# SiLU gates of the three branches rewritten from exp and reciprocal to a tanh form, with the factor one half moved into the branch output multiplies

A Trainium2 kernel in raw Bass, reviewed for correctness before it was run.

## The reference

~~~python
import math
import numpy as np
import jax
import jax.numpy as jnp
from jax import lax
D_MODEL = 2048
BATCH = 1
SEQ = 256
DEPTH = 1
N_META = 16
GRID_W = 64
C_HY = 1024
HY_ORDER = 2
HY_EMB = 33
HY_HID = 64
SHORT_K = 3
C_FN = 1024
FN_GROUPS = 4
C_NA = 1024
NA_HEADS = 16
NA_HEAD_DIM = C_NA // NA_HEADS
NA_KH_MAX = 8
NA_KW = 16
NA_QB = 16
NA_KU = 32
N_BRANCH = 3
EPS = 1e-6
NEG_INF = -1e30
SPLIT_SIZES = ((HY_ORDER + 1) * C_HY, C_HY, C_FN, C_FN, 3 * C_NA, C_NA, N_BRANCH * D_MODEL)
N_IN = sum(SPLIT_SIZES)
kernel_name = 'hybrid_hyena_fnet_natten_encoder'
def rmsnorm(x, g):
    xf = x.astype(jnp.float32)
    y = xf * lax.rsqrt(jnp.mean(xf * xf, axis=-1, keepdims=True) + EPS)
    return (y * g.astype(jnp.float32)).astype(x.dtype)
def short_conv(x, w, b):
    L = x.shape[1]
    p = SHORT_K // 2
    xp = jnp.pad(x, ((0, 0), (p, p), (0, 0)))
    y = xp[:, 0:L] * w[0]
    for j in range(1, SHORT_K):
        y = y + xp[:, j:j + L] * w[j]
    return y + b
def hyena_filters(L, w1, b1, w2, b2, w3, b3, w4, freq, decay):
    f32 = jnp.float32
    t = jnp.linspace(0.0, 1.0, L, dtype=f32)[:, None]
    bands = (HY_EMB - 1) // 2
    w = 2.0 * math.pi * jnp.arange(L, dtype=f32)[:, None] / L
    f = jnp.linspace(1e-4, bands - 1, bands, dtype=f32)[None, :]
    z = jnp.concatenate([t, jnp.cos(f * w), -jnp.sin(f * w)], axis=-1)
    fr = freq.astype(f32)
    h = jnp.sin(fr * (z @ w1.astype(f32) + b1.astype(f32)))
    h = jnp.sin(fr * (h @ w2.astype(f32) + b2.astype(f32)))
    h = jnp.sin(fr * (h @ w3.astype(f32) + b3.astype(f32)))
    h = (h @ w4.astype(f32)).reshape(L, HY_ORDER, 2, C_HY)
    h = h * jnp.exp(-t[:, :, None, None] * jnp.abs(decay.astype(f32)))
    hf = h[:, :, 0]
    hb = h[:, :, 1]
    k = jnp.concatenate([hf, jnp.zeros((1, HY_ORDER, C_HY), f32), hb[1:][::-1]], axis=0)
    return jnp.fft.rfft(k, axis=0)
def fftconv(v, kf, skip):
    L = v.shape[1]
    vf = jnp.fft.rfft(v.astype(jnp.float32), n=2 * L, axis=1)
    y = jnp.fft.irfft(vf * kf[None], n=2 * L, axis=1)[:, :L]
    return y + v.astype(jnp.float32) * skip.astype(jnp.float32)
def hyena_mixer(u, x1, x2, kf, skip):
    z = fftconv(u, kf[:, 0], skip[0])
    z = x1.astype(jnp.float32) * z
    z = fftconv(z, kf[:, 1], skip[1])
    z = x2.astype(jnp.float32) * z
    return z.astype(u.dtype)
def fourier_mixer(xb):
    B, L, C = xb.shape
    xg = xb.astype(jnp.float32).reshape(B, L, FN_GROUPS, C // FN_GROUPS)
    y = jnp.fft.fft2(xg, axes=(1, 3), norm='ortho').real
    return y.reshape(B, L, C).astype(xb.dtype)
def na_tables(rows):
    kh = min(NA_KH_MAX, rows)
    rs = np.clip(np.arange(rows) - kh // 2, 0, rows - kh)
    cs = np.clip(np.arange(GRID_W) - NA_KW // 2, 0, GRID_W - NA_KW)
    ncb = GRID_W // NA_QB
    cu = np.clip(np.arange(ncb) * NA_QB - NA_KW // 2, 0, GRID_W - NA_KU)
    col_idx = cu[:, None] + np.arange(NA_KU)[None, :]
    qcol = np.arange(ncb)[:, None] * NA_QB + np.arange(NA_QB)[None, :]
    kcol = col_idx[:, None, :]
    qcs = cs[qcol][:, :, None]
    mask = (kcol >= qcs) & (kcol < qcs + NA_KW)
    dc_idx = np.clip(kcol - qcol[:, :, None] + NA_KW - 1, 0, 2 * NA_KW - 2)
    return kh, rs, col_idx, mask, dc_idx
def neighborhood_attention(q, k, v, rpb, meta_bias):
    B, Lt, _ = q.shape
    n = Lt - N_META
    rows = n // GRID_W
    kh, rs, col_idx, mask, dc_idx = na_tables(rows)
    H, dh = NA_HEADS, NA_HEAD_DIM
    scale = dh ** -0.5
    f32 = jnp.float32
    def heads(t):
        return t.reshape(B, Lt, H, dh).transpose(0, 2, 1, 3)
    qh, kh_, vh = heads(q), heads(k), heads(v)
    q_m, k_m, v_m = qh[:, :, :N_META], kh_[:, :, :N_META], vh[:, :, :N_META]
    def grid(t):
        return t[:, :, N_META:].reshape(B, H, rows, GRID_W, dh)
    q_g, k_g, v_g = grid(qh), grid(kh_), grid(vh)
    mb = meta_bias.astype(f32)
    rpb32 = rpb.astype(f32)
    s_m = jnp.einsum('bhqd,bhmd->bhqm', q_m, k_m).astype(f32) * scale + mb[None, :, None, :]
    o_m = jnp.einsum('bhqm,bhmd->bhqd', jax.nn.softmax(s_m, axis=-1).astype(v.dtype), v_m)
    ncb = GRID_W // NA_QB
    def row(args):
        q_r, r, r0 = args
        kb = lax.dynamic_slice_in_dim(k_g, r0, kh, axis=2)[:, :, :, col_idx]
        vb = lax.dynamic_slice_in_dim(v_g, r0, kh, axis=2)[:, :, :, col_idx]
        qb = q_r.reshape(B, H, ncb, NA_QB, dh)
        s_g = jnp.einsum('bhnqd,bhrnkd->bhnqrk', qb, kb).astype(f32) * scale
        dr = r0 + jnp.arange(kh, dtype=jnp.int32) - r + (NA_KH_MAX - 1)
        bias = jnp.take(rpb32, dr, axis=1)[:, :, dc_idx]
        s_g = s_g + bias.transpose(0, 2, 3, 1, 4)[None]
        s_g = jnp.where(mask[:, :, None, :], s_g, NEG_INF)
        s_x = jnp.einsum('bhnqd,bhmd->bhnqm', qb, k_m).astype(f32) * scale + mb[None, :, None, None, :]
        s = jnp.concatenate([s_g.reshape(B, H, ncb, NA_QB, kh * NA_KU), s_x], axis=-1)
        p = jax.nn.softmax(s, axis=-1).astype(v.dtype)
        p_g = p[..., :kh * NA_KU].reshape(B, H, ncb, NA_QB, kh, NA_KU)
        p_x = p[..., kh * NA_KU:]
        o = jnp.einsum('bhnqrk,bhrnkd->bhnqd', p_g, vb) + jnp.einsum('bhnqm,bhmd->bhnqd', p_x, v_m)
        return o.reshape(B, H, GRID_W, dh)
    o_rows = lax.map(row, (jnp.moveaxis(q_g, 2, 0), jnp.arange(rows, dtype=jnp.int32),
                           jnp.asarray(rs, dtype=jnp.int32)))
    o_g = jnp.moveaxis(o_rows, 0, 2).reshape(B, H, n, dh)
    o = jnp.concatenate([o_m, o_g], axis=2)
    return o.transpose(0, 2, 1, 3).reshape(B, Lt, C_NA)
def mixer_layer(h, norm_g, w_in, conv_w, conv_b, w1, b1, w2, b2, w3, b3, w4, freq, decay, skip,
                rpb, meta_bias, w_a, w_b, w_c, w_out):
    L = h.shape[1]
    xn = rmsnorm(h, norm_g)
    z = xn @ w_in
    idx = [int(i) for i in np.cumsum(SPLIT_SIZES)[:-1]]
    hy_in, hy_gate, fn_in, fn_gate, qkv, na_gate, merge = jnp.split(z, idx, axis=-1)
    hy_in = short_conv(hy_in, conv_w, conv_b)
    u, x1, x2 = jnp.split(hy_in, HY_ORDER + 1, axis=-1)
    kf = hyena_filters(L, w1, b1, w2, b2, w3, b3, w4, freq, decay)
    y_a = hyena_mixer(u, x1, x2, kf, skip) * jax.nn.silu(hy_gate)
    y_b = fourier_mixer(fn_in) * jax.nn.silu(fn_gate)
    q, k, v = jnp.split(qkv, 3, axis=-1)
    y_c = neighborhood_attention(q, k, v, rpb, meta_bias) * jax.nn.silu(na_gate)
    g_a, g_b, g_c = jnp.split(jax.nn.sigmoid(merge), N_BRANCH, axis=-1)
    m = g_a * (y_a @ w_a) + g_b * (y_b @ w_b) + g_c * (y_c @ w_c)
    return h + m @ w_out
def setup_inputs(seed: int = 0) -> dict:
    key = jax.random.key(seed)
    ks = jax.random.split(key, 24)
    def nrm(k, shape, std):
        return std * jax.random.normal(k, shape, jnp.float32)
    L = SEQ + N_META
    decay0 = jnp.linspace(math.log(1e-2) / 1.5, math.log(1e-2) / 0.3, C_HY, dtype=jnp.float32)
    return {
        'x': nrm(ks[0], (BATCH, SEQ, D_MODEL), 1.0),
        'meta_tokens': nrm(ks[1], (N_META, D_MODEL), 1.0),
        'norm_g': 1.0 + nrm(ks[2], (DEPTH, D_MODEL), 0.02),
        'w_in': nrm(ks[3], (DEPTH, D_MODEL, N_IN), D_MODEL ** -0.5),
        'hy_conv_w': nrm(ks[4], (DEPTH, SHORT_K, (HY_ORDER + 1) * C_HY), SHORT_K ** -0.5),
        'hy_conv_b': nrm(ks[5], (DEPTH, (HY_ORDER + 1) * C_HY), 0.02),
        'hy_flt_w1': nrm(ks[6], (DEPTH, HY_EMB, HY_HID), HY_EMB ** -0.5),
        'hy_flt_b1': nrm(ks[7], (DEPTH, HY_HID), 0.1),
        'hy_flt_w2': nrm(ks[8], (DEPTH, HY_HID, HY_HID), HY_HID ** -0.5),
        'hy_flt_b2': nrm(ks[9], (DEPTH, HY_HID), 0.1),
        'hy_flt_w3': nrm(ks[10], (DEPTH, HY_HID, HY_HID), HY_HID ** -0.5),
        'hy_flt_b3': nrm(ks[11], (DEPTH, HY_HID), 0.1),
        'hy_flt_w4': nrm(ks[12], (DEPTH, HY_HID, HY_ORDER * 2 * C_HY), 0.5 * L ** -0.5),
        'hy_flt_freq': 1.0 + nrm(ks[13], (DEPTH, HY_HID), 0.1),
        'hy_decay': jnp.broadcast_to(decay0, (DEPTH, HY_ORDER, 2, C_HY)) + nrm(ks[14], (DEPTH, HY_ORDER, 2, C_HY), 0.1),
        'hy_skip': nrm(ks[15], (DEPTH, HY_ORDER, C_HY), 0.5),
        'na_rpb': nrm(ks[16], (DEPTH, NA_HEADS, 2 * NA_KH_MAX - 1, 2 * NA_KW - 1), 0.1),
        'na_meta_bias': nrm(ks[17], (DEPTH, NA_HEADS, N_META), 0.1),
        'w_branch_a': nrm(ks[18], (DEPTH, C_HY, D_MODEL), C_HY ** -0.5),
        'w_branch_b': nrm(ks[19], (DEPTH, C_FN, D_MODEL), C_FN ** -0.5),
        'w_branch_c': nrm(ks[20], (DEPTH, C_NA, D_MODEL), C_NA ** -0.5),
        'w_out': nrm(ks[21], (DEPTH, D_MODEL, D_MODEL), D_MODEL ** -0.5),
        'final_g': 1.0 + nrm(ks[22], (D_MODEL,), 0.02),
    }
def reference(x, meta_tokens, norm_g, w_in, hy_conv_w, hy_conv_b, hy_flt_w1, hy_flt_b1, hy_flt_w2,
              hy_flt_b2, hy_flt_w3, hy_flt_b3, hy_flt_w4, hy_flt_freq, hy_decay, hy_skip, na_rpb,
              na_meta_bias, w_branch_a, w_branch_b, w_branch_c, w_out, final_g):
    B = x.shape[0]
    meta = jnp.broadcast_to(meta_tokens[None].astype(x.dtype), (B, N_META, D_MODEL))
    h = jnp.concatenate([meta, x], axis=1)
    for i in range(DEPTH):
        h = mixer_layer(h, norm_g[i], w_in[i], hy_conv_w[i], hy_conv_b[i],
                        hy_flt_w1[i], hy_flt_b1[i], hy_flt_w2[i], hy_flt_b2[i], hy_flt_w3[i], hy_flt_b3[i],
                        hy_flt_w4[i], hy_flt_freq[i], hy_decay[i], hy_skip[i],
                        na_rpb[i], na_meta_bias[i], w_branch_a[i], w_branch_b[i], w_branch_c[i], w_out[i])
    return rmsnorm(h, final_g)[:, N_META:]
_drawn_inputs = setup_inputs
def setup_inputs(seed=0):
    import zlib
    import numpy as np
    out = dict(_drawn_inputs(seed))
    spreads = {}
    factors = {'norm_g': 4.802,
     'hy_conv_b': 3.776,
     'na_rpb': 50.936,
     'na_meta_bias': 173.157,
     'final_g': 22.656}
    for name, (base, spread) in spreads.items():
        noise = np.random.default_rng([zlib.crc32(name.encode()), seed]).standard_normal(out[name].shape)
        drawn = base * np.exp(spread * noise) if base else spread * noise
        out[name] = jnp.asarray(drawn.astype(out[name].dtype))
    for name, factor in factors.items():
        out[name] = (out[name] * factor).astype(out[name].dtype)
    return out
~~~

## The kernel before

This version passed the check below.

Parts that the change does not touch are left out, as marked.

~~~python
from contextlib import ExitStack
import math
import numpy as np
import concourse.bass as bass
from concourse import mybir
F32 = mybir.dt.float32
F32R = mybir.dt.float32r
ALU = mybir.AluOpType
ACT = mybir.ActivationFunctionType
D = 2048
L = 272
NM = 16
NG = L - NM
C = 1024
CC = 256
CH = C // CC
KT = D // 128
EPS = 1e-6
GRID_W = 64
KW = 16
HEADS = 16
HC = HEADS // CH
RPB_R, RPB_C = 15, 31
HID, EMB = 64, 33
FFT_N = 2 * L
TOK = [(NM, 128), (NM + 128, 128), (0, NM)]
BLOCKS = [("u", 0, L), ("q", 6 * C, NG), ("k", 7 * C, L), ("v", 8 * C, L), ("x1", C, L), ("x2", 2 * C, NG + 2),
          ("hgate", 3 * C, NG), ("fin", 4 * C, L), ("ngate", 9 * C, NG), ("fgate", 5 * C, NG)]
NBLK = len(BLOCKS)
S1 = 2 * NBLK
W2 = CH * S1
JB = D // CC
S2 = 18
W3 = W2 + JB // 2 * S2
NW = W3 + 2 * JB
NCONST = 4
FK = CC // 2 + 1
STACK = 64 + NM
BRANCHES = (0, 2, 1)
FORDER = (0, 2, 1)
TWO_PI = 2.0 * math.pi
MAGIC = 1.5 * 2.0 ** 23
BT = NM + 6 * GRID_W + NM
RPB_W = 5 * RPB_C + GRID_W
CLAMP = 3.1415925
def constants():
# ... lines 47 to 54 left out
    def slab(*parts):
# ... lines 56 to 58 left out
        return out
    lag = pos[:, None] * om[None, :]
    half = (pos[:, None] + 0.5) * om[None, :]
    filt = np.stack([rows(np.cos(lag)), rows(-np.sin(lag))], axis=2)
    sym = np.stack([rows(np.cos(half)), rows(-np.sin(half))], axis=2)
    ch = np.arange(CC, dtype=np.float64)
    ang = TWO_PI * ((ch[:, None] * ch[None, :FK]) % CC) / CC
    fsin = np.sin(ang)
    fsin[:, [0, FK - 1]] = 0.0
    fch = np.concatenate([np.cos(ang), fsin], axis=1).reshape(2, 128, 2 * FK).transpose(1, 0, 2)
    angl = TWO_PI * ((pos[:, None] * pos[None, NM:]) % L) / L
    norm = 1.0 / math.sqrt(L * CC)
    ftok = np.stack([rows(np.cos(angl) * norm), rows(-np.sin(angl) * norm)], axis=2)
    tables = np.stack([slab(filt), slab(sym), slab(fch, rows(np.sin(angl) * norm)), slab(ftok)])
    f32 = np.float32
    t = np.linspace(0.0, 1.0, L, dtype=f32)[:, None]
    bands = (EMB - 1) // 2
    w = f32(TWO_PI) * np.arange(L, dtype=f32)[:, None] / f32(L)
    f = np.linspace(1e-4, bands - 1, bands, dtype=f32)[None, :]
    z = np.concatenate([t, np.cos(f * w), -np.sin(f * w)], axis=-1).astype(f32)
    negt = np.zeros((128, 3), f32)
# ... lines 80 to 82 left out
    cs = np.clip(col - KW // 2, 0, GRID_W - KW)
    seen = (col[None, :] >= cs[:, None]) & (col[None, :] < cs[:, None] + KW)
    mask = np.where(seen, 0.0, -1e30).astype(f32)
    mask = mask[::-1]
    return tables, np.ascontiguousarray(z.T), negt, np.concatenate([mask, mask]), np.eye(128, dtype=f32)
def build(nc, x, meta, w_stream, tables, zT, negt_in, mask_in, ident_in, params_in, mlp_in, w1, w2, w3, w4,
          decay, rpb, mbias, final_g, out):
    kg_dram = nc.dram_tensor("kspec_grid", [CH, 2, 128, 2 * 2 * CC], F32, kind="Internal").ap()
    km_dram = nc.dram_tensor("kspec_meta", [CH, 2, NM, 2 * CC], F32, kind="Internal").ap()
    y_dram = nc.dram_tensor("branch_y", [3, 128, 2 * CH, NG], F32, kind="Internal").ap()
# ... lines 93 to 147 left out
    o = place("o", [128, 2, NG])
    gate = place("gate", [128, 2, NG])
    gexp = place("gexp", [128, 2, NG])
    prod = place("prod", [128, 3, 2, CC])
    sco = place("sco", [128, 2, L])
    ystage = place("ystage", [128, 2, NG])
    rows_t = place("rows_t", [128, HC, RPB_W])
    meta_t = place("meta_t", [128, HC * NM])
# ... lines 156 to 195 left out
    CW, CB, SK, NGC = 0, 72, 96, 112
    with ExitStack() as ctx:
        ps = ctx.enter_context(nc.psum_tensor("ps", [128, 8, 512], F32))
        def sem(name):
            return ctx.enter_context(nc.semaphore(name))
# ... lines 201 to 257 left out
        n2_mm = sem("n2_mm")
        ya_done = sem("ya_done")
        yb_done = sem("yb_done")
        yc_done = sem("yc_done")
        y_written = sem("y_written")
        k_landed = sem("k_landed")
# ... lines 264 to 287 left out
        SMALL = 10
# ... lines 289 to 323 left out
        def _(pool):
# ... lines 325 to 394 left out
            def make_bias(c):
                pool.wait_ge(b_landed, (c + 1) * 48)
                for hh in range(HC):
# ... lines 398 to 400 left out
                    msk = mask[:, :].rearrange("p (a k) -> p a k", a=1).broadcast_to([128, 6, GRID_W])
                    nc.gpsimd.tensor_tensor(grid, toeplitz, msk, ALU.add)
                for lo in (0, NM + 6 * GRID_W):
                    last = nc.gpsimd.tensor_copy(bias_t[:, :, lo:lo + NM], meta_t[:, :].rearrange("p (h m) -> p h m", h=HC))
# ... lines 405 to 413 left out
            def store_y(c, branch, done):
                pool.wait_ge(done, c + 1)
                pool.dma_start(y_dram[branch, :, bass.ds(c * 2, 2), :], ystage[:, :, :]).then_inc(y_written, 16)
            load_spectrum(0, 0)
            load_bias_rows(0)
# ... lines 419 to 422 left out
            for c in range(1, CH):
                pool.wait_ge(b_ready, c)
                load_bias_rows(c)
                second_order(c - 1)
                store_y(c - 1, 0, ya_done)
                store_y(c - 1, 2, yc_done)
                pool.wait_ge(smax_done, c * HC)
                make_bias(c)
                pool.wait_ge(y_full, c * 6)
                load_spectrum(c, 0)
                store_y(c - 1, 1, yb_done)
            second_order(CH - 1)
            store_y(CH - 1, 0, ya_done)
            pool.wait_ge(inv_mm, 2 * CH)
            load_y(0, 0, 48 * CH - 16)
            store_y(CH - 1, 2, yc_done)
            pool.wait_ge(n1_mm, 3 * CH)
            load_y(1, 2, 48 * CH)
            store_y(CH - 1, 1, yb_done)
            pool.wait_ge(n2_mm, CH)
            load_y(2, 1, 48 * CH + 16)
# ... lines 444 to 454 left out
        def _(pe):
# ... lines 456 to 604 left out
            for c in range(CH):
                for t in range(S1):
# ... lines 607 to 663 left out
                    if t == 16:
                        pe.wait_ge(proj_read, c * NBLK + 10)
                        pe.wait_ge(ya_done, c + 1)
                        fnet_channels(0, 4)
                        fnet_channels(1, 5)
# ... lines 669 to 674 left out
            for i in range(JB // 2):
                for t in range(S2):
# ... lines 677 to 679 left out
                    if part == 0:
# ... lines 681 to 683 left out
                        if m == 1:
                            pe.wait_ge(yb_done, CH)
                    if part == 2:
                        pe.wait_ge(br_read, i * 6 + (m + 1))
# ... lines 688 to 721 left out
        def _(act):
            A = nc.scalar.activation
# ... lines 724 to 754 left out
            act.wait_ge(x_rstd, 1)
            A(xin[:, 1, :], xin[:, 1, :], ACT.Copy, scale=stat[:, 13:14]).then_inc(x1_scaled, 1)
            split_const(0, flat4(filt_hi), 6 * L)
            def magnitudes(c, par):
# ... lines 759 to 761 left out
            for k in range(KT):
                if k == 4:
                    sine(2)
                act.wait_ge(xt_mm, k + 1)
                ins = A(xn_hi[:, k, :], ps[:, k % 4, 0:L], ACT.Copy, scale=params[:, NGC + k:NGC + k + 1])
                ins.then_inc(xt_hi, 1)
            def envelope(c, j, par):
# ... lines 769 to 772 left out
                if c or j > 1:
                    act.wait_ge(h4_read, c * 3 + j)
                A(envel[0:n, (par + j) % 2, :, :, :], absd[0:n, par, :, :, :], ACT.Exp, scale=negt[0:n, t:t + 1]).then_inc(env_done, 1)
            def sd_high(c, j):
                t = FORDER[j]
# ... lines 778 to 785 left out
            def store_spectra(c, es):
                act.wait_ge(k_written, 16 + 32 * c)
                for e in es:
# ... lines 789 to 791 left out
                    A(dst, ps[0:TOK[f][1], e, :].rearrange("p (o n) -> p o n", o=2), ACT.Copy,
                      scale=2.0 / FFT_N).then_inc(k_evac, 1)
            def split_first(w):
                act.wait_ge(w_landed[w], 32)
                A(w_hi[:, w, :, :].rearrange("p k n -> p (k n)"), raw[:, w, :], ACT.Copy).then_inc(hi_done, 1)
            act.wait_ge(xt_mm, KT)
            magnitudes(0, 0)
            envelope(0, 0, 0)
            envelope(0, 1, 0)
            for c in range(CH):
                sd_high(c, 0)
                if c:
                    store_spectra(c - 1, (0, 1, 2))
                envelope(c, 2, c % 2)
                if c:
                    store_spectra(c - 1, (3, 4, 5))
                sd_high(c, 1)
                if c == 0:
                    split_const(1, flat4(sym_hi), 6 * L)
                if c == 1:
                    act.wait_ge(w_landed[2], 16)
                    A(fch_hi[:, :, :].rearrange("p a n -> p (a n)"), raw[:, 2, 0:4 * FK], ACT.Copy)
                    A(fsin_hi[:, :, :].rearrange("p a n -> p (a n)"), raw[:, 2, 4 * FK:4 * FK + 3 * NG],
                      ACT.Copy).then_inc(hi_done, 1)
                if c == 2:
                    split_const(3, flat4(ftok_hi), 6 * NG)
                if c + 1 < CH:
                    magnitudes(c + 1, (c + 1) % 2)
                    envelope(c + 1, 0, (c + 1) % 2)
                if c == CH - 1:
                    split_first(0)
                sd_high(c, 2)
                if c + 1 < CH:
                    envelope(c + 1, 1, (c + 1) % 2)
            split_first(1)
            store_spectra(CH - 1, range(6))
            def evac(c, name, b):
                bank = 2 * (b % 2)
                act.wait_ge(slab_used, c * S1 + (2 * b + 2))
                src = ps[:, bank:bank + 2, 0:L]
                src16 = ps[:, bank:bank + 2, 0:NG]
                if name in ("u", "x1", "x2"):
                    dst = {"u": u, "x1": x1, "x2": x2}[name]
                    t0 = {"u": 0, "x1": 8, "x2": 16}[name]
                    p0 = L - BLOCKS[b][2]
                    for i in range(2):
                        ins = A(dst[:, i, p0:L], ps[:, bank + i, 0:L - p0], ACT.Identity,
                                bias=params[:, bass.ds(c * 2 + (CB + t0 + i), 1)],
                                scale=params[:, bass.ds(c * 2 + (CW + 24 + t0 + i), 1)])
                elif name == "q":
                    for i in range(2):
                        ins = A(q_hi[:, i, :].rearrange("p (r n) -> p r n", r=4),
                                ps[:, bank + i, 0:NG].rearrange("p (r n) -> p r n", r=4)[:, :, ::-1], ACT.Copy, scale=0.125)
                elif name == "k":
                    A(k_hi[:, :, 0:L], src, ACT.Copy)
                    ins = A(k_hi[:, :, L:L + NM], ps[:, bank:bank + 2, 0:NM], ACT.Copy)
                elif name == "fin":
                    ins = A(fi_hi[:, :, :], src, ACT.Copy)
                else:
                    act.wait_ge(proj_read, c * NBLK + {"hgate": 2, "ngate": 9, "fgate": 11}[name])
                    ins = A(gexp[:, :, :], src16, ACT.Exp, scale=-1.0)
                ins.then_inc(a_ev, 1)
            def turned(n_th, done, dst, bank, ready, w=CC, twin=32):
                act.wait_ge(ready, n_th)
                A(dst[:, 0:2, :], ps[:, bank, :].rearrange("p (t n) -> p t n", t=2), ACT.Copy)
                A(dst[0:NM, 2, :], ps[0:NM, bank + 1, 0:w], ACT.Copy)
                A(dst[twin:twin + NM, 2, :], ps[0:NM, bank + 1, 0:w], ACT.Copy).then_inc(done, 1)
            def spectra(c, fs, order):
                for f in fs:
                    n = TOK[f][1]
                    act.wait_ge(y_full, c * 6 + (3 * order + f + 1))
                    ins = A(y_hi[0:n, f, :, :], prod[0:n, 2, :, :], ACT.Copy)
                    if f == 2:
                        ins = A(y_hi[32:32 + n, f, :, :], prod[0:n, 2, :, :], ACT.Copy)
                    ins.then_inc(yhi_done, 1)
            def soft(c, hh):
                act.wait_ge(smax_done, c * HC + hh + 1)
                for a in range(2):
                    ins = A(sco[:, a, :], sco[:, a, :], ACT.Exp, bias=stat[:, 2 + a:3 + a], accum_out=stat[:, 4 + a:5 + a])
                ins.then_inc(exp_done, 1)
            for c in range(0, CH):
                for t in range(S1):
                    split(slot_main(c, t + 2), t % 2, c * S1 + (t + 2))
                    if t == 1:
                        act.wait_ge(k_written, 16 + 32 * CH)
                        act.wait_ge(zeroed, 1)
                    if t % 2 and BLOCKS[t // 2][0] != "v":
                        evac(c, BLOCKS[t // 2][0], t // 2)
                    if t == 3:
                        turned(c * 3 + 1, t_hi, uT_hi, 4, t_mm)
                    if t == 4:
                        spectra(c, (0, 1), 0)
                    if t == 5:
                        spectra(c, (2,), 0)
                    if t == 6:
                        soft(c, 0)
                    if t in (8, 10, 12, 14):
                        turned(c * HC + (t - 6) // 2, pt_hi, pT_hi, 6, pt_mm, NG, 64)
                    if t == 8:
                        turned(c * 3 + 2, t_hi, vT_hi, 4, t_mm)
                    if t in (9, 11, 13):
                        soft(c, (t - 7) // 2)
                    if t == 11:
                        turned(c * 3 + 3, t_hi, uT_hi, 4, t_mm)
                    if t == 12:
                        spectra(c, (0, 1), 1)
                    if t == 13:
                        spectra(c, (2,), 1)
                    if t == 16:
                        for f in range(2):
                            act.wait_ge(n1_mm, c * 3 + f + 1)
                            A(p2_hi[:, f, :], ps[:, 4 + f, 0:2 * FK], ACT.Copy).then_inc(n1_hi, 1)
                    if t == 17:
                        act.wait_ge(n1_mm, c * 3 + 3)
                        for row in (0, 32):
                            ins = A(p2_hi[row:row + NM, 2, :], ps[0:NM, 4, 0:2 * FK], ACT.Copy)
                        ins.then_inc(n1_hi, 1)
            A(stat[:, 13:14], params[:, 0:1], ACT.Copy).then_inc(gate_done, 2)
            def split_branch(b):
                act.wait_ge(y_landed[b], 16)
# ... lines 912 to 950 left out
            for half in range(2):
                cols = slice(half * D // 2, (half + 1) * D // 2)
                A(hg[:, 1, cols], hg[:, 1, cols], ACT.Copy, scale=stat[:, 7:8]).then_inc(f1_done, 1)
        @block.vector
        def _(dve):
            V = nc.vector
# ... lines 957 to 962 left out
            class turn:
                n = 0
            def link(ins):
                turn.n += 1
                ins.then_inc(dve_link, 1)
                dve.wait_ge(dve_link, turn.n)
            def mlp_layer(layer):
                dve.wait_ge(mlp_mm, layer + 1)
                link(V.tensor_scalar(red[:, 0, :], ps[0:HID, 7, 0:L], mlpw[:, 3 * HID + layer:3 * HID + layer + 1],
                                     mlpw[:, 3 * HID + 3:3 * HID + 4], ALU.add, ALU.mult))
                link(V.tensor_scalar(red[:, 1, :], red[:, 0, :], 1.0 / TWO_PI, MAGIC, ALU.mult, ALU.add))
                link(V.tensor_scalar(red[:, 2, :], red[:, 1, :], -MAGIC, None, ALU.add))
                c1 = float(np.float32(6.28125))
                c2 = float(np.float32(TWO_PI - c1))
                c3 = float(np.float32(TWO_PI - c1 - c2))
                link(V.scalar_tensor_tensor(red[:, 1, :], red[:, 2, :], -c1, red[:, 0, :], ALU.mult, ALU.add))
                link(V.scalar_tensor_tensor(red[:, 3, :], red[:, 2, :], -c2, red[:, 1, :], ALU.mult, ALU.add))
                link(V.scalar_tensor_tensor(red[:, 1, :], red[:, 2, :], -c3, red[:, 3, :], ALU.mult, ALU.add))
                V.tensor_scalar(red[:, 0, :], red[:, 1, :], CLAMP, -CLAMP, ALU.min, ALU.max).then_inc(mlp_red, 1)
            def mean_square():
                dve.wait_ge(x_sq, 3)
                for t, (p, n) in enumerate(TOK):
                    V.tensor_scalar(stat[0:n, 4 + t:5 + t], stat[0:n, t:t + 1], 1.0 / D, EPS, ALU.mult, ALU.add).then_inc(x_var, 1)
            dve.wait_ge(first_landed, 48)
            mlp_layer(0)
# ... lines 988 to 990 left out
            for t, (p, n) in enumerate(TOK):
                last = V.reciprocal(stat[0:n, 12 + t:13 + t], stat[0:n, 8 + t:9 + t])
            last.then_inc(x_rstd, 1)
            dve.wait_ge(x_rstd, 1)
            for t in (0, 2):
                n = TOK[t][1]
                V.tensor_scalar(xin[0:n, t, :], xin[0:n, t, :], stat[0:n, 12 + t:13 + t], None, ALU.mult).then_inc(x_scaled, 1)
            mlp_layer(2)
            dve.wait_ge(small_landed, 32)
            for k in range(KT):
                dve.wait_ge(xt_hi, k + 1)
                ins = V.scalar_tensor_tensor(xn_lo[:, k, :], ps[:, k % 4, 0:L], params[:, NGC + k:NGC + k + 1],
                                             xn_hi[:, k, :].bitcast(F32), ALU.mult, ALU.subtract)
                ins.then_inc(xt_lo, 1)
            V.memset(stat[:, 15:16], 0.0).then_inc(k_evac, 6)
            V.memset(stat[:, 14:15], 0.0).then_inc(h4_read, 1)
            for c in range(CH):
                for j, t in enumerate(FORDER):
                    n = TOK[t][1]
                    nth = c * 3 + j + 1
                    env = envel[0:n, (c + j) % 2, :, :, :]
                    dve.wait_ge(env_done, nth)
                    if t == 2:
                        link(V.memset(env[0:1, :, 1, :], 0.0))
                    dve.wait_ge(h4_mm, nth)
                    V.tensor_tensor(hm[0:n, :, :, :].rearrange("p o d n -> p o (d n)"), ps[0:n, 6:8, :],
                                    env.rearrange("p o d n -> p o (d n)"), ALU.mult).then_inc(h4_read, 1)
                    dve.wait_ge(h4_read, nth + 1)
                    V.tensor_tensor(sd[0:n, 0, :, :], hm[0:n, :, 0, :], hm[0:n, :, 1, :], ALU.add)
                    V.tensor_tensor(sd[0:n, 1, :, :], hm[0:n, :, 0, :], hm[0:n, :, 1, :], ALU.subtract).then_inc(sd_done, 1)
                    dve.wait_ge(sdhi_done, nth)
                    lo = sd_lo[0:n, t, :, :, :] if t < 2 else sd_hi[64:64 + n, t, :, :, :]
                    lo_part(lo, sd[0:n, :, :, :], sd_hi[0:n, t, :, :, :]).then_inc(sdlo_done, 1)
            V.memset(stat[:, 11:12], 0.0).then_inc(proj_read, 2)
            dve.wait_ge(lo_done, NCONST)
            for w in range(2):
                split((w,), w, w)
            def evac(c, name, b):
                bank = 2 * (b % 2)
                src = ps[:, bank:bank + 2, 0:L]
                src16 = ps[:, bank:bank + 2, 0:NG]
                if name == "v":
                    dve.wait_ge(slab_used, c * S1 + (2 * b + 2))
                    V.tensor_copy(v[:, :, :], src).then_inc(proj_read, 1)
                    return
                dve.wait_ge(a_ev, c * (NBLK - 1) + (b + 1 if b < 3 else b))
                if name in ("u", "x1", "x2"):
                    dst = {"u": u, "x1": x1, "x2": x2}[name]
                    t0 = {"u": 0, "x1": 8, "x2": 16}[name]
                    def tap(j, i, to, frm):
                        return V.scalar_tensor_tensor(dst[:, i, to], ps[:, bank + i, frm],
                                                      params[:, bass.ds(c * 2 + (CW + 24 * j + t0 + i), 1)], dst[:, i, to],
                                                      ALU.mult, ALU.add)
                    p0 = L - BLOCKS[b][2]
                    tap(0, 0, slice(p0 + 1, L), slice(0, L - p0 - 1))
                    link(tap(0, 1, slice(p0 + 1, L), slice(0, L - p0 - 1)))
                    tap(2, 0, slice(p0, L - 1), slice(1, L - p0))
                    ins = tap(2, 1, slice(p0, L - 1), slice(1, L - p0))
                elif name == "q":
                    for i in range(2):
                        ins = V.scalar_tensor_tensor(q_lo[:, i, :].rearrange("p (r n) -> p r n", r=4),
                                                     ps[:, bank + i, 0:NG].rearrange("p (r n) -> p r n", r=4)[:, :, ::-1], 0.125,
                                                     q_hi[:, i, :].rearrange("p (r n) -> p r n", r=4).bitcast(F32),
                                                     ALU.mult, ALU.subtract)
                elif name == "k":
                    lo_part(k_lo[:, :, 0:L], src, k_hi[:, :, 0:L])
                    ins = lo_part(k_lo[:, :, L:L + NM], ps[:, bank:bank + 2, 0:NM], k_hi[:, :, L:L + NM])
                elif name == "fin":
                    ins = lo_part(fi_lo[:, :, :], src, fi_hi[:, :, :])
                else:
                    link(V.tensor_scalar(gexp[:, :, :], gexp[:, :, :], 1.0, None, ALU.add))
                    link(V.reciprocal(gexp[:, :, :], gexp[:, :, :]))
                    ins = V.tensor_tensor(gate[:, :, :], src16, gexp[:, :, :], ALU.mult)
                ins.then_inc(proj_read, 1)
            def turned(n_th, hi_ready, done, dst, hi, bank, w=CC, row=64):
                dve.wait_ge(hi_ready, n_th)
                lo_part(dst[:, 0:2, :], ps[:, bank, :].rearrange("p (t n) -> p t n", t=2), hi[:, 0:2, :])
                lo_part(hi[row:row + NM, 2, :], ps[0:NM, bank + 1, 0:w], hi[0:NM, 2, :]).then_inc(done, 1)
            def spectra(c, fs, order):
                for f in fs:
                    n = TOK[f][1]
                    nth = 3 * order + f + 1
                    if f == 0:
                        dve.wait_ge(k_landed, c * 64 + 32 * (order + 1))
                    dve.wait_ge(fwd_mm, c * 6 + nth)
                    bank = ps[0:n, 4 + f % 2, :].rearrange("p (r n) -> p r n", r=2)
                    V.tensor_tensor(prod[0:n, 0, :, :], bank, kspec[0:n, f, :, :], ALU.mult)
                    link(V.tensor_tensor(prod[0:n, 1, :, :], bank, kspec[0:n, f, ::-1, :], ALU.mult))
                    V.tensor_tensor(prod[0:n, 2, 0, :], prod[0:n, 0, 0, :], prod[0:n, 0, 1, :], ALU.subtract)
                    V.tensor_tensor(prod[0:n, 2, 1, :], prod[0:n, 1, 0, :], prod[0:n, 1, 1, :], ALU.add).then_inc(y_full, 1)
                    dve.wait_ge(yhi_done, c * 6 + nth)
                    lo_part(y_lo[0:n, f, :, :] if f < 2 else y_hi[64:64 + n, f, :, :], prod[0:n, 2, :, :],
                            y_hi[0:n, f, :, :]).then_inc(ylo_done, 1)
            def biased(c, hh):
                if hh == 0:
                    dve.wait_ge(b_ready, c + 1)
                dve.wait_ge(s_mm, c * HC + hh + 1)
                V.memset(stat[:, 11:12], 0.0)
                for a in range(2):
                    b0 = NM + 2 * GRID_W if a == 0 else 0
                    ins = V.tensor_tensor_reduce(sco[:, a, :], ps[:, 6 + a, 0:L], bias_t[:, hh, b0:b0 + L], 1.0, -3.0e38,
                                                 ALU.add, ALU.max, stat[:, 6 + a:7 + a])
                link(ins)
                V.tensor_scalar(stat[:, 2:4], stat[:, 6:8], -1.0, None, ALU.mult).then_inc(smax_done, 1)
            def normalized(c, hh):
                dve.wait_ge(exp_done, c * HC + hh + 1)
                link(V.reciprocal(stat[:, 8:10], stat[:, 4:6]))
                for a in range(2):
                    ins = V.tensor_scalar(sco[:, a, :], sco[:, a, :], stat[:, 8 + a:9 + a], None, ALU.mult)
                ins.then_inc(p_done, 1)
            def attended(c, hh):
                r = slice(64 * (hh % 2), 64 * (hh % 2) + 64)
                dve.wait_ge(pv_mm, c * HC + hh + 1)
                V.tensor_copy(o[r, hh // 2, :].rearrange("p (r n) -> p r n", r=4),
                              ps[r, 7, NG:2 * NG].rearrange("p (r n) -> p r n", r=4)[:, :, ::-1]).then_inc(o_done, 1)
            for c in range(0, CH):
                for t in range(S1):
                    if t in (9, 11, 13):
                        biased(c, (t - 7) // 2)
                    split(slot_main(c, t + 2), t % 2, c * S1 + (t + 2))
                    if t in (9, 11, 13):
                        normalized(c, (t - 7) // 2)
                    if t % 2:
                        evac(c, BLOCKS[t // 2][0], t // 2)
                    if t == 3:
                        turned(c * 3 + 1, t_hi, t_lo, uT_lo, uT_hi, 4)
                    if t == 4:
                        spectra(c, (0, 1), 0)
                    if t == 5:
                        spectra(c, (2,), 0)
                    if t == 6:
                        biased(c, 0)
                        normalized(c, 0)
                    if t in (8, 10, 12, 14):
                        turned(c * HC + (t - 6) // 2, pt_hi, pt_lo, pT_lo, pT_hi, 6, NG, 32)
                    if t in (10, 12, 14):
                        attended(c, (t - 10) // 2)
                    if t == 8:
                        turned(c * 3 + 2, t_hi, t_lo, vT_lo, vT_hi, 4)
                    if t == 9:
                        dve.wait_ge(inv_mm, c * 2 + 1)
                        for i in range(2):
                            ins = V.scalar_tensor_tensor(u[:, i, :], u[:, i, :], params[:, bass.ds(c * 2 + (SK + i), 1)],
                                                         ps[:, 4 + i, 0:L], ALU.mult, ALU.add)
                        link(ins)
                        V.tensor_tensor(x1[:, :, :], x1[:, :, :], u[:, :, :], ALU.mult).then_inc(z_done, 1)
                    if t == 11:
                        turned(c * 3 + 3, t_hi, t_lo, uT_lo, uT_hi, 4)
                    if t == 12:
                        spectra(c, (0, 1), 1)
                    if t == 13:
                        spectra(c, (2,), 1)
                    if t == 15:
                        dve.wait_ge(inv_mm, c * 2 + 2)
                        for i in range(2):
                            ins = V.scalar_tensor_tensor(u[:, i, NM:L], x1[:, i, NM:L],
                                                         params[:, bass.ds(c * 2 + (SK + 8 + i), 1)],
                                                         ps[:, 4 + i, 0:NG], ALU.mult, ALU.add)
                        link(ins)
                        link(V.tensor_tensor(u[:, :, NM:L], u[:, :, NM:L], x2[:, :, NM:L], ALU.mult))
                        dve.wait_ge(y_written, c * 48 + 16)
                        V.tensor_tensor(ystage[:, :, :], u[:, :, NM:L], gate[:, :, :], ALU.mult).then_inc(ya_done, 1)
                        attended(c, 3)
                    if t == 16:
                        for f in range(2):
                            dve.wait_ge(n1_hi, c * 3 + f + 1)
                            lo_part(p2_lo[:, f, :], ps[:, 4 + f, 0:2 * FK], p2_hi[:, f, :]).then_inc(n1_lo, 1)
                    if t == 17:
                        dve.wait_ge(n1_hi, c * 3 + 3)
                        lo_part(p2_hi[64:64 + NM, 2, :], ps[0:NM, 4, 0:2 * FK], p2_hi[0:NM, 2, :]).then_inc(n1_lo, 1)
                        dve.wait_ge(y_written, c * 48 + 32)
                        dve.wait_ge(proj_read, c * NBLK + 11)
                        V.tensor_tensor(ystage[:, :, :], o[:, :, :], gate[:, :, :], ALU.mult).then_inc(yc_done, 1)
                    if t == 19:
                        dve.wait_ge(n2_mm, c + 1)
                        dve.wait_ge(y_written, c * 48 + 48)
                        dve.wait_ge(proj_read, c * NBLK + 12)
                        V.tensor_tensor(ystage[:, :, :], ps[:, 4, :].rearrange("p (i n) -> p i n", i=2), gate[:, :, :],
                                        ALU.mult).then_inc(yb_done, 1)
            V.memset(stat[:, 10:11], 0.0).then_inc(br_read, 2)
            V.memset(stat[:, 14:15], 0.0).then_inc(h_sum, 2)
            def split_branch(b):
                dve.wait_ge(bhi_done, b + 1)
                lo_part(yb_lo[:, b, :, :].rearrange("p k n -> p (k n)"), y_raw[:, b, :],
                        yb_hi[:, b, :, :].rearrange("p k n -> p (k n)")).then_inc(blo_done, 1)
            def merge_turn(i, first):
                for t in range(S2):
                    if first and t in (1, 3, 5):
                        split_branch((t - 1) // 2)
                    split(slot_merge(i, t + 2), t % 2, i * S2 + (W2 + t + 2))
                    m = t // 3
                    pair = 2 * ((2 * m + 1) % 4)
                    if t % 3 == 2:
                        dve.wait_ge(slab_used, i * S2 + (W2 + t + 1))
                        dve.wait_ge(gate_done, i * 6 + (m + 3))
                        src = ps[:, pair:pair + 2, 0:NG]
                        if m % 3 == 0:
                            V.tensor_tensor(msum[:, :, :], mgate[:, m % 2, :, :], src, ALU.mult).then_inc(br_read, 1)
                        else:
                            V.tensor_tensor(mterm[:, :, :], mgate[:, m % 2, :, :], src, ALU.mult).then_inc(br_read, 1)
                            dve.wait_ge(br_read, i * 6 + (m + 3))
                            ins = V.tensor_tensor(msum[:, :, :], msum[:, :, :], mterm[:, :, :], ALU.add)
                            if m % 3 == 1:
                                link(ins)
                            else:
                                ins.then_inc(msum_done, 1)
                    if t % 9 == 8:
                        jj = t // 9
                        dve.wait_ge(mhi_done, i * 2 + (jj + 1))
                        lo_part(m_lo[:, bass.ds(i * 4 + 2 * jj, 2), :], msum[:, :, :],
                                m_hi[:, bass.ds(i * 4 + 2 * jj, 2), :]).then_inc(mlo_done, 1)
            merge_turn(0, True)
            for i in range(1, JB // 2):
                merge_turn(i, False)
            def add_block(i, nb):
                dve.wait_ge(h_landed, 48)
                dve.wait_ge(slab_used, i * 4 + (W3 + nb + 3))
                cols = h[:, :, bass.ds(i * (2 * CC) + CC * nb, CC)]
                V.tensor_tensor(cols, cols, ps[:, 2 * nb:2 * nb + 2, 0:CC], ALU.add).then_inc(h_sum, 1)
                dve.wait_ge(h_sum, i * 2 + (nb + 3))
                for tt in range(2):
                    ins = V.tensor_tensor(hg[:, tt, bass.ds(i * (2 * CC) + CC * nb, CC)],
                                          h[:, tt, bass.ds(i * (2 * CC) + CC * nb, CC)],
                                          fg[:, bass.ds(i * (2 * CC) + CC * nb, CC)], ALU.mult)
                ins.then_inc(hg_done, 1)
            for i in range(0, JB // 2 - 1):
                for t in range(4):
                    split(slot_out(i, t + 2), t % 2, i * 4 + (W3 + t + 2))
                    if t >= 2:
                        add_block(i, t - 2)
            for t in range(4):
                if t < 2:
                    split(slot_out(JB // 2 - 1, t + 2), t % 2, NW - 2 + t)
                if t >= 2:
                    add_block(JB // 2 - 1, t - 2)
            dve.wait_ge(f_sq, JB)
            link(V.tensor_reduce(stat[:, 0:2], fsq[:, :, :], mybir.AxisListType.X, ALU.add))
            V.tensor_scalar(stat[:, 4:6], stat[:, 0:2], 1.0 / D, EPS, ALU.mult, ALU.add).then_inc(f_var, 1)
            dve.wait_ge(f_std, 1)
            dve.wait_ge(hg_done, JB)
            V.reciprocal(stat[:, 6:8], stat[:, 8:10]).then_inc(f_rstd, 1)
            dve.wait_ge(f_rstd, 1)
            for half in range(2):
                cols = slice(half * D // 2, (half + 1) * D // 2)
                V.tensor_scalar(hg[:, 0, cols], hg[:, 0, cols], stat[:, 6:7], None, ALU.mult).then_inc(f_done, 1)
def slab_stream(w_in, wa, wb, wc, wo):
    def slab(w, k0, c0):
        return w[k0:k0 + 1024, c0:c0 + CC].reshape(8, 128, CC).transpose(1, 0, 2).reshape(128, 8 * CC)
    turned = np.concatenate([np.arange(128), np.arange(CC - 1, 127, -1)])
    by_chunk = (np.arange(CH)[:, None] * CC + turned[None, :]).reshape(-1)
    wb = wb[by_chunk]
    w_in = w_in.copy()
# ... lines 1243 to 1260 left out
def kernel(x, meta_tokens, norm_g, w_in, hy_conv_w, hy_conv_b, hy_flt_w1, hy_flt_b1, hy_flt_w2, hy_flt_b2, hy_flt_w3,
# ... lines 1262 to 1292 left out
    args = {n: nc.dram_tensor(n, a.shape, mybir.dt.from_np(a.dtype), kind="ExternalInput").ap() for n, a in arrays.items()}
    out = nc.dram_tensor("out", [NG, D], F32, kind="ExternalOutput").ap()
# ... lines 1295 to 1298 left out
~~~

## The change

The SiLU gates of the three branches are computed as x * (1 + tanh(x/2)) / 2 instead of x / (1 + exp(-x)). ScalarE evaluates the tanh straight from the projection banks. VectorE forms (tanh + 1) * x in one fused instruction, replacing an add, a reciprocal and a multiply with their two self-waits. The remaining factor 0.5 is folded into the multiplies that write `ystage`, so VectorE does less work per gate block and the projection banks are released sooner.

~~~diff
--- before.py
+++ after.py
@@ -848,9 +848,9 @@
                 elif name == "fin":
                     ins = A(fi_hi[:, :, :], src, ACT.Copy)
                 else:
                     act.wait_ge(proj_read, c * NBLK + {"hgate": 2, "ngate": 9, "fgate": 11}[name])
-                    ins = A(gexp[:, :, :], src16, ACT.Exp, scale=-1.0)
+                    ins = A(gexp[:, :, :], src16, ACT.Tanh, scale=0.5)
                 ins.then_inc(a_ev, 1)
             def turned(n_th, done, dst, bank, ready, w=CC, twin=32):
                 act.wait_ge(ready, n_th)
                 A(dst[:, 0:2, :], ps[:, bank, :].rearrange("p (t n) -> p t n", t=2), ACT.Copy)
@@ -1057,11 +1057,9 @@
                     ins = lo_part(k_lo[:, :, L:L + NM], ps[:, bank:bank + 2, 0:NM], k_hi[:, :, L:L + NM])
                 elif name == "fin":
                     ins = lo_part(fi_lo[:, :, :], src, fi_hi[:, :, :])
                 else:
-                    link(V.tensor_scalar(gexp[:, :, :], gexp[:, :, :], 1.0, None, ALU.add))
-                    link(V.reciprocal(gexp[:, :, :], gexp[:, :, :]))
-                    ins = V.tensor_tensor(gate[:, :, :], src16, gexp[:, :, :], ALU.mult)
+                    ins = V.scalar_tensor_tensor(gate[:, :, :], gexp[:, :, :], 1.0, src16, ALU.add, ALU.mult)
                 ins.then_inc(proj_read, 1)
             def turned(n_th, hi_ready, done, dst, hi, bank, w=CC, row=64):
                 dve.wait_ge(hi_ready, n_th)
                 lo_part(dst[:, 0:2, :], ps[:, bank, :].rearrange("p (t n) -> p t n", t=2), hi[:, 0:2, :])
@@ -1148,9 +1146,9 @@
                                                          ps[:, 4 + i, 0:NG], ALU.mult, ALU.add)
                         link(ins)
                         link(V.tensor_tensor(u[:, :, NM:L], u[:, :, NM:L], x2[:, :, NM:L], ALU.mult))
                         dve.wait_ge(y_written, c * 48 + 16)
-                        V.tensor_tensor(ystage[:, :, :], u[:, :, NM:L], gate[:, :, :], ALU.mult).then_inc(ya_done, 1)
+                        V.scalar_tensor_tensor(ystage[:, :, :], u[:, :, NM:L], 0.5, gate[:, :, :], ALU.mult, ALU.mult).then_inc(ya_done, 1)
                         attended(c, 3)
                     if t == 16:
                         for f in range(2):
                             dve.wait_ge(n1_hi, c * 3 + f + 1)
@@ -1159,15 +1157,15 @@
                         dve.wait_ge(n1_hi, c * 3 + 3)
                         lo_part(p2_hi[64:64 + NM, 2, :], ps[0:NM, 4, 0:2 * FK], p2_hi[0:NM, 2, :]).then_inc(n1_lo, 1)
                         dve.wait_ge(y_written, c * 48 + 32)
                         dve.wait_ge(proj_read, c * NBLK + 11)
-                        V.tensor_tensor(ystage[:, :, :], o[:, :, :], gate[:, :, :], ALU.mult).then_inc(yc_done, 1)
+                        V.scalar_tensor_tensor(ystage[:, :, :], o[:, :, :], 0.5, gate[:, :, :], ALU.mult, ALU.mult).then_inc(yc_done, 1)
                     if t == 19:
                         dve.wait_ge(n2_mm, c + 1)
                         dve.wait_ge(y_written, c * 48 + 48)
                         dve.wait_ge(proj_read, c * NBLK + 12)
-                        V.tensor_tensor(ystage[:, :, :], ps[:, 4, :].rearrange("p (i n) -> p i n", i=2), gate[:, :, :],
-                                        ALU.mult).then_inc(yb_done, 1)
+                        V.scalar_tensor_tensor(ystage[:, :, :], ps[:, 4, :].rearrange("p (i n) -> p i n", i=2), 0.5,
+                                               gate[:, :, :], ALU.mult, ALU.mult).then_inc(yb_done, 1)
             V.memset(stat[:, 10:11], 0.0).then_inc(br_read, 2)
             V.memset(stat[:, 14:15], 0.0).then_inc(h_sum, 2)
             def split_branch(b):
                 dve.wait_ge(bhi_done, b + 1)
~~~

## The check

The check is the build for the chip, then a run in the instruction-level simulator with its race detector on. The run must end, and the outputs must be finite and agree with the reference within bounds. The ways it can end:

A. it passes
B. a data race: two accesses to the same memory (SBUF, PSUM or DRAM) that nothing orders, a PSUM bank conflict among them
C. a semaphore race: a wait that different increments can meet, or an increment or clear that is not ordered with a wait and can change what the wait sees
D. deadlock or hang: instructions wait on each other for ever, whether the build finds the cycle, the simulator stops, or the run times out
E. NaN or inf turns up in an output or on the way
F. wrong values: finite, but they differ from the reference by more than the check allows
G. a read of memory that was never written or still holds another tile's data, or an access out of bounds
H. the build refuses the kernel: no space, an operand or instruction that the hardware rules do not allow, or a check of the builder such as low-precision accumulation
I. the chip stops the program with an error

## The review, before the run

**Algebra.** sigmoid(x) = (1 + tanh(x/2)) / 2. `ACT.Tanh, scale=0.5` gives the tanh, and the fused op forms `(gexp + 1.0) * src16`. All three consumers of `gate` (`ya_done`, `yc_done`, `yb_done`) carry the 0.5, and no other reader is shown. For large negative x the sum 1 + tanh cancels, leaving an absolute error near |x| * 3e-8. With x of order 5 to 25 that is harmless. tanh cannot overflow.

**Operands.**
- `gate`, `gexp` and `src16` are all [128, 2, 256].
- Each fused op has at most one PSUM tensor input. PSUM as second input is already used in `scalar_tensor_tensor(u..., ps[:, 4 + i, 0:L], ...)`, and 3-D forms in the `q_lo` evacuation.
- Immediate scalars are already used in `mlp_layer`.
- The SBUF inputs all start at partition 0, so the Vector page's rule on start quadrants is met.
- The Trainium skill's ScalarE page lists tanh in the exp table set, so `soft` and the gates need no table switch.

**`proj_read` counts.** It starts at 2, and each of the ten blocks still adds one. After hgate it is 10c+9, after ngate 10c+11, after fgate 10c+12. ScalarE's waits before overwriting `gexp` (2, 9, 11) still mean that the previous gate op has finished reading it. `a_ev` still gets one increment per block that ScalarE evacuates (all but v).

**PSUM banks.** ScalarE reads after `slab_used`, VectorE reads after `a_ev`, and `proj_read` releases the pair from the last VectorE read. This is unchanged.

**`gate` written, then read on VectorE.**
- ya at t=15: the hgate write at t=13 precedes linked ops in `spectra` and at t=15.
- yc: `dve.wait_ge(proj_read, c * NBLK + 11)` needs the ngate write. In-order completion also covers `o` from `attended(c, 3)`, which the removed links used to cover.
- yb: the wait for `c * NBLK + 12` needs the fgate write.

**`gate` read, then overwritten.** The removed links also made every earlier VectorE op complete before `gate` was rewritten, so each reuse needs checking.
- yb of trip c, then hgate of c+1: many links intervene.
- ya at t=15, then ngate at t=17: PE waits `ya_done, c + 1` before `fnet_channels`. That leads to `n1_mm`, `n1_hi` and VectorE's wait at t=16, so the pair is ordered.
- yc at t=17, then fgate at t=19: no semaphore path is visible. The `a_ev` wait leads to `slab_used` c*20+20 and `proj_read` 10c+11. Slab 19 is split at the top of t=17, before yc, and 10c+11 is the ngate write, also before yc. `n1_lo` is incremented just before yc. `y_written` c*48+48 does depend on yc, but it is waited on only after the fgate write.

That last pair is the place that deserves the least trust. It is a write after a read on one in-order engine, with the splits of t=18 and t=19 between. The later op streams its operands after the earlier one, so the bytes are safe in practice. The Vector page's measured same-engine hazard is read-after-write, and no such pair lost its wait. The write-after-write on `gate` (ngate, then fgate) is ordered by the 10c+11 wait. A detector that demands a semaphore even for a same-engine write after read would reject this pair. No line of the passing version shows an unordered pair of that kind, so the code does not settle it.

**`ystage`.** Each write still follows the `y_written` wait for the previous store. Its increments are unchanged.

**Deadlock.** Only self-waits were removed. `turn.n` is counted while the code is emitted, so the remaining `dve_link` thresholds stay consistent.

**Uninitialised memory.** `gexp` is fully written by ScalarE and `gate` fully by VectorE before use.

Chances: A 0.52, B 0.37, C 0.01, D 0.01, E 0.01, F 0.04, G 0.01, H 0.02, I 0.01.

Forecast: A

## The result

The version failed with a data race.

~~~text
RaceCondition: Single-core race (core 0)
WRITE(gate_88) without proper synchronization with prior op READ(gate_88) which is DVE instruction #235, but this WRITE is only synchronized with DVE instructions through #233.
Prior Instruction I-12170 : DVE TensorScalarPtr wait:S[proj_read]>=11 out=[dt.float32@ystage_92_set:[[512, 128], [1, 512]]] in=[dt.float32@o_87_set:[[512, 128], [1, 512]], 0.5, dt.float32@gate_88_set:[[512, 128], [1, 512]]] op0=AluOpType.mult reverse0=False op1=AluOpType.mult reverse1=False apply_transpose=False is_tensor_scalar_addr=False is_scalar_tensor_tensor=True is_tensor_tensor_scan=False negate_second_output=False  update:S[yc_done]++1
Current Instruction I-12176 : DVE TensorScalarPtr wait:S[a_ev]>=9 out=[dt.float32@gate_88_set:[[512, 128], [1, 512]]] in=[dt.float32@gexp_89_set:[[512, 128], [1, 512]], 1, dt.float32@ps_set+1024:[[4096, 128], [512, 2], [1, 256]]] op0=AluOpType.add reverse0=False op1=AluOpType.mult reverse1=False apply_transpose=False is_tensor_scalar_addr=False is_scalar_tensor_tensor=True is_tensor_tensor_scan=False negate_second_output=False  update:S[proj_read]++1
~~~

## The repair

A later version passed the same check. Against the failing version:

~~~diff
--- before.py
+++ after.py
@@ -1052,18 +1052,21 @@
                                                      ps[:, bank + i, 0:NG].rearrange("p (r n) -> p r n", r=4)[:, :, ::-1], 0.125,
                                                      q_hi[:, i, :].rearrange("p (r n) -> p r n", r=4).bitcast(F32),
                                                      ALU.mult, ALU.subtract)
                 elif name == "k":
                     lo_part(k_lo[:, :, 0:L], src, k_hi[:, :, 0:L])
                     ins = lo_part(k_lo[:, :, L:L + NM], ps[:, bank:bank + 2, 0:NM], k_hi[:, :, L:L + NM])
                 elif name == "fin":
                     ins = lo_part(fi_lo[:, :, :], src, fi_hi[:, :, :])
                 else:
+                    done, turns = {"hgate": (yb_done, c), "ngate": (ya_done, c + 1), "fgate": (yc_done, c + 1)}[name]
+                    if turns:
+                        dve.wait_ge(done, turns)
                     ins = V.scalar_tensor_tensor(gate[:, :, :], gexp[:, :, :], 1.0, src16, ALU.add, ALU.mult)
                 ins.then_inc(proj_read, 1)
             def turned(n_th, hi_ready, done, dst, hi, bank, w=CC, row=64):
                 dve.wait_ge(hi_ready, n_th)
                 lo_part(dst[:, 0:2, :], ps[:, bank, :].rearrange("p (t n) -> p t n", t=2), hi[:, 0:2, :])
                 lo_part(hi[row:row + NM, 2, :], ps[0:NM, bank + 1, 0:w], hi[0:NM, 2, :]).then_inc(done, 1)
             def spectra(c, fs, order):
                 for f in fs:
                     n = TOK[f][1]
~~~

## Why

The fault is what the change took out of the gate branch of VectorE's `evac`. The two deleted lines that carried links were `link(V.tensor_scalar(gexp[:, :, :], gexp[:, :, :], 1.0, None, ALU.add))` and `link(V.reciprocal(gexp[:, :, :], gexp[:, :, :]))`.

`link` increments `dve_link` from the instruction and makes VectorE wait for that count. The links ordered the steps on `gexp`. They also made every earlier VectorE instruction complete before the following write of `gate`. The fused replacement needs no intermediate step, so its links went, and the second service went with them.

The message can be counted out in trip c = 0.

- The prior READ waits `S[proj_read]>=11` and updates `yc_done`. It is the multiply at t = 17. `proj_read` starts at 2, and the nine blocks up to ngate bring it to 11.
- The current WRITE waits `S[a_ev]>=9` and reads `ps_set+1024`. That is block b = 9, fgate at t = 19, in bank 2 * (9 % 2) = 2, and 2 * 512 = 1024.

The write must be ordered after the read of `gate`. Its one explicit wait is for ScalarE's fgate tanh. That tanh waits for `slab_used` 20 and `proj_read` 11, and the second is met by the ngate write, before the yc multiply in VectorE's order. The `slab_used` wait and the waits in the splits at t = 18 and t = 19 evidently do not lead to that multiply either.

The tool's numbers agree: the read is #235 and the write is ordered only through #233. If `lo_part` is one instruction and waits are not numbered, ngate, `lo_part` and yc are #233, #234 and #235. The numbering rule and the body of `lo_part` are not printed, so that identification is an inference.

In the repair, the working part is the fgate entry, `(yc_done, c + 1)`, with `dve.wait_ge(done, turns)`. Only the yc multiply increments `yc_done` in the printed lines, once per trip, so a count of c + 1 means trip c's multiply has completed. VectorE then rewrites `gate`. The multiply comes earlier in VectorE's own code, so the wait cannot deadlock. It orders the very two accesses named in the message, which makes it a cure and not a way to hide the pair from the detector.

The other two entries look redundant.

- `(ya_done, c + 1)` for ngate: PE waits for `ya_done` before `fnet_channels`. Through `n1_mm` and `n1_hi` that reaches VectorE's wait at t = 16. The detector stopped at fgate, not at the earlier ngate write, which fits that ordering.
- `(yb_done, c)` for hgate: many links lie between t = 19 of one trip and t = 13 of the next. `if turns` only skips the wait at c = 0, where there is no earlier reader.

Whether the fgate entry alone would pass is not run. It is the smallest repair that the printed lines support.

The tanh form, the `0.5` factors and the three fused `ystage` writes have nothing to do with the failure. The repair leaves them untouched and that version passed, so their arithmetic and operand forms are accepted.

The run stopped at one race. It does not by itself say what a failing version with only that pair ordered would have met next.

## On a chip

Probably only the checker objects, but that is not settled. Both instructions run in order on VectorE with the splits of t = 18 and t = 19 between them in the code, and the Trainium skill's page "VectorE: DVE Perf Modes" measures stale data for a same-engine read after write, not for a write after a read. No chip run is shown.

## The review in hindsight

The review found the exact pair and the right reason: "yc at t=17, then fgate at t=19: no semaphore path is visible". It still forecast A, with B at 0.37.

The step that went wrong is "The later op streams its operands after the earlier one, so the bytes are safe in practice". That answers what a chip would do, while the check runs a race detector that asks for an ordering. The review assumed, without support, that program order on one engine might satisfy the detector.

It then called the question open: "No line of the passing version shows an unordered pair of that kind, so the code does not settle it". That observation leans the other way. In the printed VectorE code, the reused buffers that can be traced are separated by a `link` or a semaphore path. One example is `sd`: `lo_part` reads it, and `dve.wait_ge(h4_read, nth + 1)` stands before the next write. A passing kernel that shows no bare same-engine rewrite gives no evidence that such a rewrite is accepted.

The change deleted the waits that ordered this pair, which the review itself stated: "The removed links also made every earlier VectorE op complete before `gate` was rewritten". Having found a pair with no path, it should have forecast B. The rest of its tracing holds.

## What to carry to other kernels

When a fusion removes an intermediate instruction, list everything its self-wait ordered, not only the value it passed on. When VectorE waits on a semaphore that its own instruction increments, as `link` does, the wait also covers the VectorE compute instructions before that one, though not DMAs an engine has issued, and so may be all that guards a later reuse of a buffer. This race detector rejected a write after a read that had no semaphore path, although both instructions were on VectorE. The cure here was to wait, before the rewrite, on the semaphore that the last reader already increments, at a count that is reached only when that reader has completed.
